# A change to a kernel

A Trainium2 kernel in raw Bass. Each change is traced through the code before it is run; then its result is given, and at the end why.

## The inputs

From the reference program:

~~~python
D_MODEL = 2048
BATCH = 1
SEQ = 256
DEPTH = 1
N_MEM = 256
D_MIX = 2 * D_MODEL
D_SSD = D_MIX // 2
D_SC = D_MIX - D_SSD
SSD_HEADDIM = 64
SSD_HEADS = D_SSD // SSD_HEADDIM
SSD_GROUPS = 4
SSD_STATE = 128
SSD_CONV = 4
SSD_CHUNK = 256
D_XBC = D_SSD + 2 * SSD_GROUPS * SSD_STATE
DT_MIN = 1e-3
DT_MAX = 1e-1
SC_CONV = 3
SC_GROUPS = 16
XA_HEADS = 4
XA_HEADDIM = 128
D_XA = XA_HEADS * XA_HEADDIM
D_FF = ((8 * D_MODEL + 3 * 256 - 1) // (3 * 256)) * 256
NORM_EPS = 1e-5
D_IN_PROJ = D_SSD + D_XBC + SSD_HEADS + 3 * D_SC
IN_SPLITS = [D_SSD,
             D_SSD + D_XBC,
             D_SSD + D_XBC + SSD_HEADS,
             D_SSD + D_XBC + SSD_HEADS + D_SC,
             D_SSD + D_XBC + SSD_HEADS + 2 * D_SC]
CHUNK = 64
Q_BLOCK = 128
HEAD_DIM = 64
N_HEADS_DIFF = D_MODEL // (4 * HEAD_DIM)
N_HEADS_SB = D_MODEL // (4 * HEAD_DIM)
N_HEADS_CH = D_MODEL // (4 * HEAD_DIM)
DIFF_WIDTH = N_HEADS_DIFF * 2 * HEAD_DIM
SB_WIDTH = N_HEADS_SB * HEAD_DIM
def setup_inputs(seed=0):
    out = dict(first_inputs(seed))
    for name, value in second_inputs(seed + 1).items():
        if name != "x":
            out[name + "_2"] = value
    return out
def setup_inputs(seed=0):
    import zlib
    import numpy as np
    out = dict(_drawn_inputs(seed))
    spreads = {}
    factors = {'d_skip': 6.176,
     'ssd_norm': 3.839,
     'sc_norm': 4.28,
     'mem_norm': 8.0,
     'norm_xa': 8.0,
     'norm_ffn': 4.111,
     'lambda_q2_2': 8.0,
     'lambda_k2_2': 7.822,
     'diff_subln_2': 2.747,
     'sb_norm_2': 2.841,
     'ch_norm_2': 2.889,
     'conv_b_2': 7.018,
     'lambda_q1_2': 64.0,
     'lambda_k1_2': 8.0,
     'ffn_norm_2': 3.43}
    for name, (base, spread) in spreads.items():
        noise = np.random.default_rng([zlib.crc32(name.encode()), seed]).standard_normal(out[name].shape)
        drawn = base * np.exp(spread * noise) if base else spread * noise
        out[name] = jnp.asarray(drawn.astype(out[name].dtype))
    for name, factor in factors.items():
        out[name] = (out[name] * factor).astype(out[name].dtype)
    return out
~~~

## The kernel

This version passes the check below. Parts that the changes do not touch are left out, as marked.

~~~python
from contextlib import ExitStack
import numpy as np
import concourse.bass as bass
from concourse import mybir
F32 = mybir.dt.float32
F32R = mybir.dt.float32r
ALU = mybir.AluOpType
ACT = mybir.ActivationFunctionType
AX = mybir.AxisListType.X
P = 128
T = 256
BLK = 128
SUB = 8 * BLK
UNIT = 2 * SUB
NRAW = 3
NW = 4
NEG = -1e30
LN_EXP = 6
PARTS = [(0, 16), (16, 32), (32, 44)]
VEC = [
    ("norm_mix", 16), ("ssd_conv_w", 96), ("ssd_conv_b", 24), ("sc_conv_w", 48), ("sc_norm", 16),
    ("ssd_norm", 16), ("norm_xa", 16), ("mem_norm", 16), ("norm_ffn", 16), ("norm_final", 16),
# ... lines 23 to 26 left out
VOFF = {}
# ... lines 28 to 31 left out
NVEC = _o
# ... lines 33 to 35 left out
def offsets(table):
    out, at = {}, 0
    for name, w in table:
        out[name] = (at, w)
        at += w
    return out, at
C1OFF, NC1 = offsets(C1)
C2OFF, NC2 = offsets(C2)
UNITS = [("w_in", 89), ("w_out", 32), ("w_q", 4), ("w_k", 4), ("w_v", 4), ("w_o", 4), ("ffn", 132),
         ("w_qkv_2", 48), ("w_o_2", 16), ("ffn_2", 132)]
class Bound:
    def matmul(self, *a, **k):
        return lambda e: e.matmul(*a, **k)
    def transpose(self, *a, **k):
        return lambda e: e.transpose(*a, **k)
    def activation(self, out, in_, func, **k):
        self.func = func
        return lambda e: e.activation(out, in_, func, **k)
    def tensor_tensor(self, *a, **k):
        return lambda e: e.tensor_tensor(*a, **k)
    def tensor_scalar(self, *a, **k):
        return lambda e: e.tensor_scalar(*a, **k)
    def scalar_tensor_tensor(self, *a, **k):
        return lambda e: e.scalar_tensor_tensor(*a, **k)
    def tensor_reduce(self, *a, **k):
        return lambda e: e.tensor_reduce(*a, **k)
    def tensor_copy(self, *a, **k):
        return lambda e: e.tensor_copy(*a, **k)
    def reciprocal(self, *a, **k):
        return lambda e: e.reciprocal(*a, **k)
BOUND = Bound()
class Engine:
    def __init__(self, sem):
        self.sem, self.n, self.todo = sem, 0, []
        self.tables = None
    def __call__(self, fn, *waits, sig=True):
# ... lines 72 to 79 left out
        elif BOUND.func == ACT.Silu:
            self.tables = None
        self.todo.append((waits, bound, self.sem if sig else None))
        return (self.sem, self.n)
    def dma(self, out, in_, sem, *waits):
        self.todo.append((waits, lambda e: e.dma_start(out, in_).then_inc(sem, 16), None))
    def play(self, e):
        seen = {}
        for waits, fn, sem in self.todo:
# ... lines 89 to 100 left out
class Pool:
    def __init__(self, bufs):
        self.free = [(b, ()) for b in bufs]
    def get(self):
        return self.free.pop(0)
    def put(self, buf, *toks):
        self.free.append((buf, toks))
class Operand:
    def __init__(self, t):
        self.t = t
        self.tok = [()] * 16
        self.free = ()
    def hi(self, k, n=1):
        return self.t[:, 0, k * T:(k + n) * T]
    def lo(self, k, n=1):
        return self.t[:, 1, k * T:(k + n) * T]
def build(nc, d, out):
    ctx = ExitStack()
    with ctx:
        def sb(name, shape, dt=F32):
            return ctx.enter_context(nc.sbuf_tensor(name, shape, dt))
        def sem(name):
            return ctx.enter_context(nc.semaphore(name))
# ... lines 124 to 126 left out
        X = sb("X", [P, 16 * T])
        H = Operand(sb("H", [P, 2, 16 * T], F32R))
        Y = Operand(sb("Y", [P, 2, 16 * T], F32R))
        CR = sb("CR", [P, 640], F32R)
        ADT = sb("ADT", [P, 4, 32], F32R)
        AR = sb("AR", [P, 17352])
        PS = ctx.enter_context(nc.psum_tensor("PS", [P, 8, 512], F32))
        pe, act, dve, pool, sp = (Engine(sem(n)) for n in ("s_pe", "s_act", "s_dve", "s_pool", "s_sp"))
        s_w = [sem(f"s_w{i}") for i in range(NRAW)]
        s_x = [sem(f"s_x{i}") for i in range(4)]
        s_c, s_v, s_m, s_c2, s_g, s_h, s_out = (sem(n) for n in ("s_c", "s_v", "s_m", "s_c2", "s_g", "s_h", "s_out"))
        def xt(k, n=1):
            return X[:, k * T:(k + n) * T]
        G0 = 12288
# ... lines 141 to 143 left out
        SM = AR[:, g1:g1 + 512]
        g1 += 512
        g_bufs = [AR[:, g1 + 512 * i:g1 + 512 * i + 512] for i in range(6)]
        def col(name, i=0):
            o = VOFF[name][0] + i
            return vec[:, o:o + 1]
        def cst(name):
            o, w = C1OFF[name]
            return c1[:, o:o + w]
# ... lines 153 to 156 left out
        misc = Pool([PS[:, i, :] for i in range(3, 8)])
        tmp = Pool(list(g_bufs))
        order = [(name, i) for name, n in UNITS for i in range(n)]
        n_sub = 2 * len(order)
        hi_tok, lo_tok, done = {}, {}, {}
        state = {"load": 0, "split": 0, "blk": 0}
        def load():
            u = state["load"]
            if u >= len(order):
                return
            state["load"] += 1
            name, i = order[u]
            waits = (lo_tok[2 * (u - NRAW) + 1],) if u >= NRAW else ()
            sp.dma(raw[:, u % NRAW, :], d[name][i], s_w[u % NRAW], *waits)
        def split():
            s = state["split"]
# ... lines 173 to 175 left out
            u = s // 2
            src = raw[:, u % NRAW, (s % 2) * SUB:(s % 2 + 1) * SUB]
            landed = (s_w[u % NRAW], 16 * (u // NRAW + 1))
            used = (done[s - NW],) if s >= NW else ()
            b = s % NW
            hi_tok[s] = act(lambda e: e.activation(whi[:, b, :], src, ACT.Copy), landed, *used)
            lo_tok[s] = dve(lambda e: e.tensor_tensor(wlo[:, b, :], src, whi[:, b, :].bitcast(F32), ALU.subtract),
                            hi_tok[s], landed, *used)
            if s % 2:
                load()
        active, queue = [], []
        room = [3]
        def holding(n, task):
            return n, task
        def step(width=4):
            if queue and len(active) < width and queue[0][0] <= room[0]:
                n, g = queue.pop(0)
                room[0] -= n
                active.append((n, g))
            for n, g in list(active):
                try:
                    next(g)
                except StopIteration:
                    active.remove((n, g))
                    room[0] += n
        def pause(n):
            for _ in range(n):
                yield
        def drain():
            while queue or active:
                step()
        def mm(out_, l, r, start, stop, *waits, sig=False):
            return pe(lambda e: e.matmul(out_, l, r, start=start, stop=stop), *waits, sig=sig)
        def block(width, outs, pairs, first, last, waits):
            b = state["blk"]
            s, o = b // 8, (b % 8) * BLK
            state["blk"] = b + width
            ws = (hi_tok[s], lo_tok[s]) + tuple(waits)
            wh, wl = whi[:, s % NW, o:o + width * BLK], wlo[:, s % NW, o:o + width * BLK]
            end = (b + width) % 8 == 0
            tok = None
            for n, (out_, (xh, xl)) in enumerate(zip(outs, pairs)):
                ops = [(wh, xh), (wh, xl), (wl, xh)] if width == 1 else [(xh, wh), (xl, wh), (xh, wl)]
                for i, (l, r) in enumerate(ops):
                    sig = i == 2 and n == len(outs) - 1 and (end or last)
                    tok = mm(out_, l, r, first and i == 0, last and i == 2, *(ws if n == i == 0 else ()), sig=sig)
            if end:
                done[s] = tok
# ... lines 224 to 227 left out
        def mtiles(op, K, n=2, k0=0):
            bank, free = acc.get()
            for m in range(n):
                for k in range(K):
                    tok = block(1, [bank[:, m * T:(m + 1) * T]], [(op.hi(k0 + k), op.lo(k0 + k))], k == 0, k == K - 1,
                                op.tok[k0 + k] + (free if k == 0 else ()))
            return bank, tok
        def rows(op):
            (b0, f0), (b1, f1) = acc.get(), acc.get()
            for k in range(16):
                tok = block(2, [b0[:, 0:T], b1[:, 0:T]],
                            [(op.hi(k)[:, t * P:(t + 1) * P], op.lo(k)[:, t * P:(t + 1) * P]) for t in range(2)],
                            k == 0, k == 15, op.tok[k] + ((f0 + f1) if k == 0 else ()))
            return (b0, b1), tok
        def halves(op, k, n, src, *waits):
            hi, lo = op.hi(k, n), op.lo(k, n)
            a = act(lambda e: e.activation(hi, src, ACT.Copy), *waits, *op.free)
            b = dve(lambda e: e.tensor_tensor(lo, src, hi.bitcast(F32), ALU.subtract), a, *waits, *op.free)
            for i in range(n):
                op.tok[k + i] = (a, b)
            return b
        def root(dst, ms, scale, eps, *waits):
            a = act(lambda e: e.activation(dst, ms, ACT.Ln, bias=eps, scale=scale), *waits)
            return a, act(lambda e: e.activation(dst, dst, ACT.Exp, scale=-0.5), a)
        class Sum:
            def __init__(self):
                self.buf, self.w = tmp.get()
                self.tok = None
            def add(self, src, *waits):
                if self.tok is None:
                    self.tok = act(lambda e: e.activation(self.buf, src, ACT.Square), *waits, *self.w)
                    return self.tok
                q, w = tmp.get()
                a = act(lambda e: e.activation(q, src, ACT.Square), *waits, *w)
                self.tok = pool(lambda e: e.tensor_tensor(self.buf, self.buf, q, ALU.add), a, self.tok)
                tmp.put(q, self.tok)
                return a
        class Norm:
            def __init__(self, s, eps, r, cols=None, free=()):
                self.s, self.eps, self.r, self.cols, self.free, self.ok = s, eps, r, cols, free, None
            def task(self, lag=4):
                yield from pause(lag)
                s = self.s
                bank, f = misc.get()
                mm(bank[:, 0:T], ones, s.buf[:, 0:T], True, False, s.tok, *f)
                t = mm(bank[:, 0:T], ones, s.buf[:, T:2 * T], False, True, sig=True)
                if self.cols is not None:
                    for i in range(2):
                        mm(bank[:, T + i:T + i + 1], s.buf[:, i * P:(i + 1) * P], ones[:, 0:1], True, False)
                        t = mm(bank[:, T + i:T + i + 1], s.buf[:, T + i * P:T + (i + 1) * P], ones[:, 0:1], False, True,
                               sig=True)
                    root(self.cols, bank[:, T:T + 2], 1.0 / 2048, self.eps, t)
                a, self.ok = root(self.r, bank[:, 0:T], 1.0 / 2048, self.eps, t, *self.free)
                misc.put(bank, a)
                tmp.put(s.buf, t)
        def need(n):
            while n.ok is None:
                step()
            return n.ok
        def both(r):
            return r.unsqueeze(1).to_broadcast([P, 2, T])
        def two(x):
            return x.rearrange("p (a b) -> p a b", a=2)
        def times(dst, src, r, *waits):
            return dve(lambda e: e.tensor_tensor(two(dst), two(src), both(r), ALU.mult), *waits)
        def gained(op, k, src, gain, *waits):
            hi, lo, g = op.hi(k), op.lo(k), col(gain, k) if isinstance(gain, str) else gain[:, k:k + 1]
            a = act(lambda e: e.activation(hi, src, ACT.Copy, scale=g), *waits, *op.free)
            b = dve(lambda e: e.scalar_tensor_tensor(lo, src, g, hi.bitcast(F32), ALU.mult, ALU.subtract), a, *waits, *op.free)
            op.tok[k] = (a, b)
        def load_x(i):
            sp.dma(xt(4 * i, 4), d["x"][:, 4 * i * T:(4 * i + 4) * T], s_x[i])
        act.dma(vec, d["vec"], s_v)
        load_x(0)
        load()
# ... lines 303 to 305 left out
        load()
        act.dma(c1, d["c1"], s_c)
        C_OK, V_OK = (s_c, 16), (s_v, 16)
        split()
        dve(None, V_OK, sig=False)
        act(None, V_OK, sig=False)
# ... lines 312 to 320 left out
        RN, RSQ, RN2 = AR[:, 17096:17352], SM[:, 224:480], SM[:, 224:480]
        sx = Sum()
        nx = Norm(sx, col("eps5"), RN)
        def first_squares():
            for k in range(0, 16, 2):
                sx.add(xt(k, 2), (s_x[k // 4], 16))
                if k % 4:
                    yield
            pe(None, cr2, C_OK, sig=False)
            yield from nx.task(6)
# ... lines 331 to 336 left out
        Z, XS, CB = AR[:, 0:4096], AR[:, 4096:8192], AR[:, 8192:9728]
        def conv(dst, src, taps, bias, waits, width):
            w = [lambda i=i: taps(i) for i in range(width)]
            last = w[width - 1]()
            if bias is None:
                t = dve(lambda e: e.tensor_scalar(dst[:, 0:T], src[:, 0:T], last, None, ALU.mult), *waits)
            else:
                t = dve(lambda e: e.tensor_scalar(dst[:, 0:T], src[:, 0:T], last, bias, ALU.mult, ALU.add), *waits)
            for sh in range(1, width):
                wi = w[width - 1 - sh]()
                t = dve(lambda e, sh=sh, wi=wi: e.scalar_tensor_tensor(
                    dst[:, sh:T], src[:, 0:T - sh], wi, dst[:, sh:T], ALU.mult, ALU.add), t)
            return t
# ... lines 350 to 363 left out
        for j in range(8):
# ... lines 365 to 374 left out
            for i in range(2):
                vt = conv(v[:, i * T:(i + 1) * T], u[:, i * T:(i + 1) * T],
                          lambda n, i=i, j=j: col("sc_conv_w", n * 16 + 2 * j + i), None, (c,) + w, 3)
            tmp.put(u, vt)
            vt = times(v, v, RN, vt)
            bb, tb = mtiles(H, 16)
            vt = dve(lambda e, v=v, bb=bb: e.tensor_tensor(v, bb, v, ALU.mult), tb, vt)
            acc.put(bb, vt)
            queue.append(holding(1, sc_norm(j, v, vt)))
        def xbc(i0, dst, ready, *waits):
            bank, t = mtiles(H, 16)
            u, w = tmp.get()
            t = times(u, bank, RN, t, *w)
            acc.put(bank, t)
            q, w = tmp.get()
            for i in range(2):
                ct = conv(q[:, i * T:(i + 1) * T], u[:, i * T:(i + 1) * T],
                          lambda n, i=i: col("ssd_conv_w", n * 24 + i0 + i), col("ssd_conv_b", i0 + i), (t,) + w, 4)
            tmp.put(u, ct)
            a = act(lambda e: e.activation(dst if dst is not None else q, q, ACT.Silu), ct, *waits)
            if dst is not None:
                tmp.put(q, a)
            return q, a
        for i in range(4):
            _, bc_tok = xbc(16 + 2 * i, Z[:, i * 512:(i + 1) * 512], None)
        BM, CM_ = Z[:, 0:1024], Z[:, 1024:2048]
        cb_tok = [None] * 4
        def cb_task():
            yield from pause(4)
            for g in range(4):
                bank, f = misc.get()
                mm(bank[:, 0:256], BM[:, g * T:g * T + 128], CM_[:, g * T:(g + 1) * T], True, True, bc_tok, *f)
                t = mm(bank[:, 256:384], BM[:, g * T + 128:(g + 1) * T], CM_[:, g * T + 128:(g + 1) * T], True, True, sig=True)
                cb_tok[g] = act(lambda e, g=g, bank=bank: e.activation(CB[:, g * 384:(g + 1) * 384], bank[:, 0:384], ACT.Copy), t)
                misc.put(bank, cb_tok[g])
                yield
        queue.append(holding(0, cb_task()))
        bdt, tdt = mtiles(H, 16, 1)
        dtT = SM[:, 0:64]
        nacs = SM[:, 64:128]
        arow = SM[:, 128:160]
        adt = SM[:, 160:224]
        ssd_ready = []
        def dt_task():
            x, w = tmp.get()
            y, w2 = tmp.get()
            xv, ab, e1, u1 = (q[0:32, :] for q in (x[:, 0:T], x[:, T:2 * T], y[:, 0:T], y[:, T:2 * T]))
            c = dve(lambda e: e.tensor_tensor(xv, bdt[0:32, 0:T], RN[0:32, :], ALU.mult), tdt, *w, *w2)
            acc.put(bdt, c)
            ar = act(lambda e: e.activation(arow, vec[:, VOFF["a_log"][0]:VOFF["a_log"][0] + 32], ACT.Exp))
            c = dve(lambda e: e.tensor_scalar(xv, xv, col("dt_bias")[0:32, :], None, ALU.add), c)
            a = act(lambda e: e.activation(ab, xv, ACT.Abs), c)
            a = act(lambda e: e.activation(e1, ab, ACT.Exp, scale=-1.0), a)
            c1_ = dve(lambda e: e.tensor_scalar(u1, e1, 1.0, None, ALU.add), a)
            a = act(lambda e: e.activation(ab, u1, ACT.Ln), c1_)
            yield from pause(2)
            c = dve(lambda e: e.tensor_scalar(u1, u1, -1.0, None, ALU.add), a)
            m, wm = tmp.get()
            mk, rc = m[0:32, 0:T], m[0:32, T:2 * T]
            c = dve(lambda e: e.tensor_scalar(mk, u1, 0.0, None, ALU.is_equal), c, *wm)
            yield
            k1 = dve(lambda e: e.tensor_tensor(u1, u1, mk, ALU.add), c)
            k2 = dve(lambda e: e.tensor_tensor(ab, ab, mk, ALU.add), c)
            k3 = dve(lambda e: e.reciprocal(rc, u1), k1)
            k4 = dve(lambda e: e.tensor_tensor(ab, ab, e1, ALU.mult), k2)
            k5 = dve(lambda e: e.tensor_tensor(ab, ab, rc, ALU.mult), k3, k4)
            k6 = dve(lambda e: e.scalar_tensor_tensor(xv, xv, 0.0, ab, ALU.max, ALU.add), k5)
            yield from pause(7)
            bank, f = misc.get()
            for t in range(2):
                tt = pe(lambda e, t=t: e.transpose(bank[:, t * 32:(t + 1) * 32], xv[:, t * P:(t + 1) * P], ident[0:32, 0:32]),
                        k6, *f)
            c = dve(lambda e: e.tensor_copy(dtT, bank[:, 0:64]), tt)
            misc.put(bank, c)
            tmp.put(x, tt)
            tmp.put(y, k6)
            tmp.put(m, k6)
            for t in range(2):
                c2 = dve(lambda e, t=t: e.scalar_tensor_tensor(adt[:, t * 32:(t + 1) * 32], dtT[:, t * 32:(t + 1) * 32], -1.0,
                                                                 arow, ALU.mult, ALU.mult), c, ar)
            h = dve(lambda e: e.tensor_copy(ADT[:, 0:2, :], adt), c2)
            l = dve(lambda e: e.tensor_tensor(ADT[:, 2:4, :], adt, ADT[:, 0:2, :].bitcast(F32).rearrange("p a b -> p (a b)"),
                                              ALU.subtract), h)
            yield from pause(3)
            bank, f = misc.get()
            mm(bank[:, 0:32], tri[:, 0:128], adt[:, 0:32], True, True, c2, *f)
            mm(bank[:, 32:64], ones, adt[:, 0:32], True, False)
            t = mm(bank[:, 32:64], tri[:, 0:128], adt[:, 32:64], False, True, sig=True)
            c = dve(lambda e: e.tensor_scalar(nacs, bank[:, 0:64], -1.0, None, ALU.mult), t)
            misc.put(bank, c)
            ssd_ready.extend([c, l])
        queue.append(holding(3, dt_task()))
        xs_tok = [None] * 8
        def xs_task(j, q, a):
            yield from pause(6)
            bank, f = misc.get()
            for t in range(2):
                for i in range(2):
                    tt = pe(lambda e, t=t, i=i: e.transpose(bank[:, t * T + i * P:t * T + (i + 1) * P],
                                                              q[:, i * T + t * P:i * T + (t + 1) * P], ident), a, *f)
            dst = XS.rearrange("p (t n) -> p t n", t=2)[:, :, j * T:(j + 1) * T]
            xs_tok[j] = act(lambda e: e.activation(dst, bank.rearrange("p (t n) -> p t n", t=2), ACT.Copy), tt)
            misc.put(bank, xs_tok[j])
            tmp.put(q, tt)
        for j in range(8):
            q, a = xbc(2 * j, None, None)
            queue.append(holding(0, xs_task(j, q, a)))
        while None in cb_tok:
            step()
# ... lines 484 to 528 left out
        def ssd_group(g):
# ... lines 530 to 533 left out
            for p in range(2):
                q, w = tmp.get()
                a = act(lambda e, p=p, q=q: e.activation(q, zs[p], ACT.Square), z_tok[4 * g + 2 * p], z_tok[4 * g + 2 * p + 1], *w)
                qs.append(q)
            yield from pause(4)
            bank, f = misc.get()
            for n in range(4):
                t = mm(bank[:, 0:T], ones, qs[n // 2][:, (n % 2) * T:(n % 2 + 1) * T], n == 0, n == 3, a, *f, sig=n == 3)
            r = qs[0][:, 0:T]
            a1, rt = root(r, bank[:, 0:T], 1.0 / 512, col("eps5"), t)
            misc.put(bank, a1)
            tmp.put(qs[1], t)
            yield from pause(2)
            while not z_all or len(z_end) < g:
                yield
            for p in range(2):
                for i in range(2):
                    k = 4 * g + 2 * p + i
                    c = dve(lambda e, k=k: e.scalar_tensor_tensor(
                        Z[:, k * T:(k + 1) * T], Z[:, k * T:(k + 1) * T], col("ssd_norm", k), r, ALU.mult, ALU.mult),
                        rt, z_tok[k])
                last = halves(H, 4 * g + 2 * p, 2, zs[p], c)
                yield
            tmp.put(qs[0], c)
            z_end.append(last)
        pair_done, z_all, z_end = [False] * 16, [], []
        for g in range(4):
            for i in range(4):
                queue.append(holding(2, ssd_pair(4 * g + i)))
        for g in range(4):
            queue.append(holding(2, ssd_group(g)))
        for j in range(8):
            bank, t = mtiles(H, 16)
            zj = Z[:, j * 512:(j + 1) * 512]
            c = times(zj, bank, RN, t, *cb_tok)
            acc.put(bank, c)
            a = act(lambda e, zj=zj: e.activation(zj, zj, ACT.Silu), c)
            z_tok[2 * j] = z_tok[2 * j + 1] = a
        H.free = (t,)
        z_all.append(t)
        def residual(bank, t, j, s=None, op=None, gain=None):
            c = dve(lambda e: e.tensor_tensor(xt(2 * j, 2), xt(2 * j, 2), bank, ALU.add), t)
            acc.put(bank, c)
            if op is not None:
                for i in range(2):
                    gained(op, 2 * j + i, xt(2 * j + i), gain, c)
            if s is not None:
                s.add(xt(2 * j, 2), c)
        for j in range(8):
            bank, t = mtiles(Y, 16)
            residual(bank, t, j)
        Y.free = (t,)
        drain()
        act.dma(XS, d["mem"], s_m, t, *[z_tok[i] for i in range(16)])
        mcol = SM[:, 200:202]
        sm = Sum()
        rmb, rmw = tmp.get()
        nm = Norm(sm, col("eps5"), rmb[:, 0:T], mcol, rmw)
        def mem_squares():
            yield from pause(14)
            for k in range(0, 16, 2):
                sm.add(XS[:, k * T:(k + 2) * T], (s_m, 16))
                if k % 4:
                    yield
            yield from nm.task()
        def mem_operand():
            for k in range(16):
                gained(H, k, XS[:, k * T:(k + 1) * T], "mem_norm", (s_m, 16))
                if k % 2:
                    yield
        queue.append(holding(1, mem_squares()))
        sx = Sum()
        for j in range(8):
            bank, t = mtiles(H, 16)
            residual(bank, t, j, sx, Y, "norm_xa")
        H.free = (t,)
        drain()
        nx = Norm(sx, col("eps5"), RN)
        queue.append(holding(0, nx.task()))
        queue.append(holding(0, mem_operand()))
        KT, VM, QT = Z[:, 0:1024], Z[:, 1024:2048], Z[:, 2048:3072]
        for j in range(2):
            bank, t = mtiles(Y, 16)
            dst = QT[:, j * 512:(j + 1) * 512]
            q_tok = dve(lambda e, bank=bank, dst=dst: e.scalar_tensor_tensor(
                two(dst), two(bank), 128.0 ** -0.5, both(RN), ALU.mult, ALU.mult), t, need(nx), *z_end)
            acc.put(bank, q_tok)
        Y.free = (t,)
        drain()
        for j in range(2):
            bank, t = mtiles(H, 16)
            k_tok = times(KT[:, j * 512:(j + 1) * 512], bank, rmb[:, 0:T], t, nm.ok, *z_end)
            acc.put(bank, k_tok)
        tmp.put(rmb, k_tok)
        v_tok = []
        stat = SM[:, 160:192]
        def xa_head(h):
            st = stat[:, 8 * h:8 * h + 8]
            bank, f = misc.get()
            for t in range(2):
                tt = mm(bank[:, t * T:(t + 1) * T], QT[:, h * T + t * P:h * T + (t + 1) * P], KT[:, h * T:(h + 1) * T],
                        True, True, q_tok, k_tok, *f, sig=t == 1)
            yield
            c = dve(lambda e: e.tensor_reduce(st[:, 0:2], bank.rearrange("p (t n) -> p t n", t=2), AX, ALU.max, negate=True), tt)
            yield
            Pb, w = tmp.get()
            for t in range(2):
                a = act(lambda e, t=t: e.activation(Pb[:, t * T:(t + 1) * T], bank[:, t * T:(t + 1) * T], ACT.Exp,
                                                     bias=st[:, t:t + 1], accum_out=st[:, 2 + t:3 + t]), c, *w)
            misc.put(bank, a)
            yield
            c = dve(lambda e: e.reciprocal(st[:, 4:6], st[:, 2:4]), a)
            for t in range(2):
                cn = dve(lambda e, t=t: e.tensor_scalar(Pb[:, t * T:(t + 1) * T], Pb[:, t * T:(t + 1) * T],
                                                        st[:, 4 + t:5 + t], None, ALU.mult), c)
            yield from pause(2)
            bank, f = misc.get()
            for m in range(2):
                for t in range(2):
                    tt = pe(lambda e, m=m, t=t: e.transpose(bank[:, m * T + t * P:m * T + (t + 1) * P],
                                                              Pb[:, t * T + m * P:t * T + (m + 1) * P], ident), cn, *f)
            yield
            PT, w = tmp.get()
            a = act(lambda e: e.activation(PT, bank, ACT.Copy), tt, *w)
            misc.put(bank, a)
            tmp.put(Pb, tt)
            yield from pause(2)
            while len(v_tok) < 4:
                yield
            bank, f = misc.get()
            for m in range(2):
                tt = mm(bank[:, 0:T], VM[:, m * 512 + h * P:m * 512 + (h + 1) * P], PT[:, m * T:(m + 1) * T],
                        m == 0, m == 1, a, *v_tok, *f, sig=m == 1)
            tmp.put(PT, tt)
            misc.put(bank, halves(Y, h, 1, bank[:, 0:T], tt))
        for h in range(4):
            queue.append(holding(1, xa_head(h)))
        for j in range(2):
            banks, t = rows(H)
            for m in range(2):
                v_tok.append(act(lambda e, j=j, m=m, b=banks[m]: e.activation(
                    VM[:, m * 512 + j * T:m * 512 + (j + 1) * T], b[:, 0:T], ACT.Copy, scale=mcol[:, m:m + 1]), t, nm.ok))
                acc.put(banks[m], v_tok[-1])
        H.free = (t,)
        drain()
        c2_free = [t for b, toks in tmp.free if any(b is m for m in mix) for t in toks]
        tmp.free = [x for x in tmp.free if not any(x[0] is m for m in mix)]
        room[0] -= 5
        sx = Sum()
        for j in range(8):
            bank, t = mtiles(Y, 4)
            residual(bank, t, j, sx, H, "norm_ffn")
        Y.free = (t,)
        def ffn(conv2, eps, op, gain):
            s = None
            n = Norm(sx, eps, RN)
            queue.append(holding(0, n.task(5)))
            for a0, a1 in PARTS:
                for j in range(a0, a1, 2):
# ... lines 693 to 724 left out
        def k2(name):
            o, w = C2OFF[name]
            return c2[:, o:o + w]
# ... lines 728 to 732 left out
        scratch = nc.dram_tensor("rel_rows", [8, 512], F32).ap()
# ... lines 734 to 780 left out
        def middle():
            yield from n1.task(3)
            for k in range(16):
                c = dve(lambda e, k=k: e.scalar_tensor_tensor(xt(k), xt(k), col("norm_final", k), RN, ALU.mult, ALU.mult),
                        n1.ok, *H.tok[k])
                if k % 2:
                    s2.add(xt(k - 1, 2), c)
                    yield
            yield from n2.task(6)
            c = dve(lambda e: e.tensor_tensor(RN, RN, RN2, ALU.mult), n2.ok, c)
            rr.append(dve(lambda e: e.tensor_tensor(SM[:, 496:498], SM[:, 496:498], SM[:, 498:500], ALU.mult), c))
        queue.append(holding(1, middle()))
        QA, KA, VA = AR[:, 0:2048], AR[:, 2048:4096], AR[:, 4096:6144]
        QB, KB, VB = AR[:, 6144:7168], AR[:, 7168:8192], AR[:, 8192:9216]
        QC, KC, VC = AR[:, 0:1024], AR[:, 1024:2048], AR[:, 2048:3072]
        HK = AR[:, 3072:5120]
        def qk(dq, dk, n, *waits, slopes=(1.0,) * 8):
            todo = [(dst, sc, j) for dst, sc in ((dq, 0.125), (dk, 1.0)) for j in range(n // 2)]
            late = 0 if rr else 2
            banks = []
            for i, (dst, sc, j) in enumerate(todo):
                banks.append(mtiles(H, 16))
                if i < late:
                    continue
                while not rr:
                    step()
                for dst, sc, j in todo[0:i + 1] if i == late else [todo[i]]:
                    bank, t = banks.pop(0)
                    for h in (2 * j, 2 * j + 1):
                        o = h * T
                        s_ = sc / slopes[h] if dst is dq else sc
                        b_ = dve(lambda e: e.scalar_tensor_tensor(dst[:, o:o + T], bank[:, o % 512:o % 512 + T], s_, RN,
                                                                  ALU.mult, ALU.mult), t, rr[0], *waits)
                    acc.put(bank, b_)
            return b_, t
        def values(dv, n, *waits):
            for j in range(n // 2):
                banks, t = rows(H)
                for m in range(2):
                    a = act(lambda e, j=j, m=m, b=banks[m]: e.activation(
                        dv[:, m * n * P + j * T:m * n * P + (j + 1) * T], b[:, 0:T], ACT.Copy,
                        scale=SM[:, 496 + m:497 + m]), t, rr[0], *waits)
                    acc.put(banks[m], a)
            return a, t
        slopes = [2.0 ** -(h + 1) for h in range(8)]
        a_tok, t = qk(QA, KA, 8, slopes=slopes)
        def scaled(o_bank, tt, mat, scale, eps, gain, tile, *waits):
            q, w = tmp.get()
            a = act(lambda e: e.activation(q[:, 0:T], o_bank[:, 0:T], ACT.Square), tt, *w, *waits)
            yield from pause(2)
            bank, f = misc.get()
            t = mm(bank[:, 0:T], mat, q[:, 0:T], True, True, a, *f, sig=True)
            yield
            a1, rt = root(q[:, T:2 * T], bank[:, 0:T], scale, eps, t)
            misc.put(bank, a1)
            yield from pause(2)
            c = dve(lambda e: e.scalar_tensor_tensor(q[:, 0:T], o_bank[:, 0:T], gain, q[:, T:2 * T], ALU.mult, ALU.mult), rt)
            misc.put(o_bank, c)
            yield
            tmp.put(q, halves(Y, tile, 1, q[:, 0:T], c))
        def turn(heads):
            banks = []
            for Wb, wt in heads:
                bank, f = misc.get()
                for o, s in ((0, 0), (128, 128), (256, 256)):
                    tt = pe(lambda e, o=o, s=s: e.transpose(bank[:, o:o + 128], Wb[:, s:s + 128], ident), wt, *f)
                banks.append((bank, tt))
            yield
            turned = []
            for (Wb, wt), (bank, tt) in zip(heads, banks):
                WT, w = tmp.get()
                a = act(lambda e: e.activation(WT[:, 0:384], bank[:, 0:384], ACT.Copy), tt, *w)
                misc.put(bank, a)
                tmp.put(Wb, tt)
                turned.append((WT, a))
            yield from pause(2)
            return turned
        def diff_head(h):
            st = SM[:, 16 + 16 * h:32 + 16 * h]
            Ps = []
            for c in range(2):
                bank, f = misc.get()
                lo_, hi_ = 64 * c, 64 * c + 64
                mm(bank[:, 0:384], Ir, Dr, True, False, dr_tok[0], *f)
                mm(bank[:, 0:128], QA[lo_:hi_, h * T:h * T + 128], KA[lo_:hi_, h * T:h * T + 128], False, False, a_tok)
                tt = mm(bank[:, 128:384], QA[lo_:hi_, h * T + 128:(h + 1) * T], KA[lo_:hi_, h * T:(h + 1) * T],
                        False, True, sig=True)
                yield
                for o, n, i in ((0, 128, 0), (128, 256, 1)):
                    cm = dve(lambda e, o=o, n=n, i=i, bank=bank, c=c: e.tensor_reduce(
                        st[:, 2 * c + i:2 * c + i + 1], bank[:, o:o + n], AX, ALU.max, negate=True), tt)
                cm = dve(lambda e: e.tensor_scalar(st[:, 2 * c:2 * c + 2], st[:, 2 * c:2 * c + 2], slopes[h], None, ALU.mult), cm)
                yield
                Pb, w = tmp.get()
                for o, n, i in ((0, 128, 0), (128, 256, 1)):
                    a = act(lambda e, o=o, n=n, i=i, bank=bank, c=c, Pb=Pb: e.activation(
                        Pb[:, o:o + n], bank[:, o:o + n], ACT.Exp, bias=st[:, 2 * c + i:2 * c + i + 1], scale=slopes[h],
                        accum_out=st[:, 4 + 2 * c + i:5 + 2 * c + i]), cm, *w)
                misc.put(bank, a)
                Ps.append(Pb)
                yield
            r = dve(lambda e: e.reciprocal(st[:, 8:12], st[:, 4:8]), a)
            r0 = dve(lambda e: e.tensor_scalar(st[:, 8:10], st[:, 8:10], inv, None, ALU.mult), r, *lam_ok)
            r1 = dve(lambda e: e.tensor_scalar(st[:, 10:12], st[:, 10:12], nlam, None, ALU.mult), r)
            for o, n, i in ((0, 128, 0), (128, 256, 1)):
                m = dve(lambda e, o=o, n=n, i=i: e.tensor_scalar(Ps[1][:, o:o + n], Ps[1][:, o:o + n],
                                                                 st[:, 10 + i:11 + i], None, ALU.mult), r1)
                wt = dve(lambda e, o=o, n=n, i=i: e.scalar_tensor_tensor(
                    Ps[0][:, o:o + n], Ps[0][:, o:o + n], st[:, 8 + i:9 + i], Ps[1][:, o:o + n], ALU.mult, ALU.add), m, r0)
            tmp.put(Ps[1], wt)
            yield from pause(3)
            WT, a = (yield from turn([(Ps[0], wt)]))[0]
            while not av_tok:
                yield
            bank, f = misc.get()
            mm(bank[:, 0:T], VA[:, h * P:(h + 1) * P], WT[:, 0:256], True, False, a, av_tok[0], *f)
            tt = mm(bank[:, 128:256], VA[:, 1024 + h * P:1024 + (h + 1) * P], WT[:, 256:384], False, True, sig=True)
            tmp.put(WT, tt)
            pv_tok.append(tt)
            yield from scaled(bank, tt, ones, 1.0 / 128, eps_a, gain_a, h, *lam_ok)
        pv_tok = []
        for h in range(8):
            queue.append(holding(2, diff_head(h)))
        av_tok = []
        av_tok.append(values(VA, 8)[0])
        b_tok, t = qk(QB, KB, 4)
        NM, CMk, TRI2, BD, J = k2("nm"), k2("cm"), k2("tri2"), k2("bd"), k2("flip")
        bv_tok, cv_tok = [], []
        def stick_pair(i):
            heads = []
            for p in range(2):
                lo_, hi_ = 64 * p, 64 * p + 64
                bank, f = misc.get()
                mm(bank[:, 0:256], KB[lo_:hi_, i * T:i * T + 128], QB[lo_:hi_, i * T:(i + 1) * T], True, True, b_tok, *f)
                tt = mm(bank[:, 256:384], KB[lo_:hi_, i * T + 128:(i + 1) * T], QB[lo_:hi_, i * T + 128:(i + 1) * T],
# ... lines 916 to 919 left out
            for bank, tt in banks:
# ... lines 921 to 925 left out
                heads.append((z, q, c))
            yield from pause(2)
            for z, q, c in heads:
                a0 = act(lambda e: e.activation(q[:, 0:384], q[:, 0:384], ACT.Exp, scale=-1.0), c)
# ... lines 930 to 973 left out
            yield from scaled(o_bank, tt, BD, 1.0 / 64, col("eps6"), col("sb_norm_2", i), 8 + i)
        def band_pair(i):
            heads = []
            for p in range(2):
                h = 2 * i + p
                lo_, hi_ = 64 * p, 64 * p + 64
                bank, f = misc.get()
                hk_ = HK[:, h * T:(h + 1) * T]
                mm(bank[:, 0:128], J, hk_[:, 128:256], True, False, (s_h, 16), *f)
                mm(bank[:, 0:128], QC[lo_:hi_, i * T:i * T + 128], KC[lo_:hi_, i * T:i * T + 128], False, False, c_tok)
                mm(bank[:, 64:128], Ir, MCr, False, True, mc_tok[0])
                mm(bank[:, 128:384], J, hk_, True, False)
                mm(bank[:, 128:384], QC[lo_:hi_, i * T + 128:(i + 1) * T], KC[lo_:hi_, i * T:(i + 1) * T], False, False)
                tt = mm(bank[:, 320:384], Ir, MCr, False, True, sig=True)
                heads.append((bank, tt))
            yield
            banks, heads = heads, []
            for p, (bank, tt) in enumerate(banks):
                st = SM[:, 96 + 16 * (2 * i + p):112 + 16 * (2 * i + p)]
                for o, n, k in ((0, 128, 0), (128, 256, 1)):
                    cm = dve(lambda e: e.tensor_reduce(st[:, k:k + 1], bank[:, o:o + n], AX, ALU.max, negate=True), tt)
                heads.append((bank, st, cm))
            yield from pause(2)
            banks, heads = heads, []
            for bank, st, cm in banks:
                Pb, w = tmp.get()
                for o, n, k in ((0, 128, 0), (128, 256, 1)):
                    a = act(lambda e: e.activation(Pb[:, o:o + n], bank[:, o:o + n], ACT.Exp, bias=st[:, k:k + 1],
                                                   accum_out=st[:, 2 + k:3 + k]), cm, *w)
                misc.put(bank, a)
                heads.append((Pb, st, a))
            yield from pause(2)
            wts = []
            for Pb, st, a in heads:
                r = dve(lambda e: e.reciprocal(st[:, 4:6], st[:, 2:4]), a)
                for o, n, k in ((0, 128, 0), (128, 256, 1)):
                    wt = dve(lambda e: e.tensor_scalar(Pb[:, o:o + n], Pb[:, o:o + n], st[:, 4 + k:5 + k], None, ALU.mult), r)
                wts.append(wt)
            yield from pause(3)
            turned = yield from turn([(Pb, wt) for (Pb, st, a), wt in zip(heads, wts)])
            while not cv_tok:
                yield
            o_bank, f = misc.get()
            for p, (WT, a) in enumerate(turned):
                h = 2 * i + p
                o = o_bank[64 * p:64 * p + 64, 0:T]
                mm(o, VC[:, h * 64:h * 64 + 64], WT[:, 0:256], True, False, a, cv_tok[0], *f)
                tt = mm(o[:, 128:256], VC[:, 512 + h * 64:512 + h * 64 + 64], WT[:, 256:384], False, True, sig=True)
                tmp.put(WT, tt)
            yield from scaled(o_bank, tt, BD, 1.0 / 64, col("eps6"), col("ch_norm_2", i), 12 + i)
        for i in range(4):
            queue.append(holding(4, stick_pair(i)))
        bv_tok.append(values(VB, 4)[0])
        while len(pv_tok) < 8:
            step()
        act.dma(HK.rearrange("p (h n) -> p h n", h=8), hank_src, s_h, *pv_tok, (s_g, 32))
        c_tok, t = qk(QC, KC, 4, *pv_tok)
        for i in range(4):
            queue.append(holding(3, band_pair(i)))
        c_last, t = values(VC, 4, *pv_tok)
        cv_tok.append(c_last)
        H.free = (t,)
        for j in range(8):
            bank, t = mtiles(Y, 8)
            residual(bank, t, j)
        drain()
        sx = Sum()
        for j in range(8):
            bank, t = mtiles(Y, 8, 2, 8)
            residual(bank, t, j, sx, H, "ffn_norm_2")
        Y.free = (t,)
        sx = ffn(True, col("eps6"), None, None)
        outs = 0
        nx = Norm(sx, col("eps6"), RN)
        for _ in nx.task():
            pass
        for k in range(16):
            c = dve(lambda e, k=k: e.scalar_tensor_tensor(xt(k), xt(k), col("final_norm_2", k), RN, ALU.mult, ALU.mult), nx.ok)
            if k % 4 == 3:
                sp.dma(out[:, (k - 3) * T:(k + 1) * T], xt(k - 3, 4), s_out, c)
                outs += 16
        sp(None, (s_out, outs), (s_g, 32), (s_h, 16), sig=False)
        assert state["blk"] == 16 * len(order), (state, len(order))
        with nc.Block() as blk:
            @blk.sync
            def _(e):
                sp.play(e)
            @blk.scalar
            def _(e):
                act.play(e)
            @blk.vector
            def _(e):
                dve.play(e)
            @blk.gpsimd
            def _(e):
                pool.play(e)
            @blk.tensor
            def _(e):
                pe.play(e)
def tiles(w):
    k, n = w.shape
    return w.reshape(k // P, P, n // P, P).transpose(2, 0, 1, 3).reshape(-1, P, P)
def wide(w):
    k, n = w.shape
    return w.reshape(k // P, P, n // T, 2, P).transpose(2, 0, 3, 1, 4).reshape(-1, P, P)
def units(*blocks):
    b = np.concatenate(blocks)
    return np.ascontiguousarray(b.reshape(-1, 16, P, P).transpose(0, 2, 1, 3)).reshape(-1, P, UNIT)
def pairs(*ws):
    n = ws[0].shape[1]
    return [tiles(w[:, c:c + T]) for c in range(0, n, T) for w in ws]
def ffn_units(gate, up, down):
    out = []
    for a0, a1 in PARTS:
        out += pairs(gate[:, a0 * P:a1 * P], up[:, a0 * P:a1 * P])
        out.append(tiles(down[a0 * P:a1 * P]))
    return units(*out)
def columns(v):
    return np.ascontiguousarray(v.reshape(-1, P).T)
# ... lines 1093 to 1112 left out
    def fm(x):
        return np.ascontiguousarray(x.reshape(T, 16, P).transpose(2, 1, 0)).reshape(P, 16 * T)
# ... lines 1115 to 1143 left out
def kernel(**inputs):
# ... lines 1145 to 1150 left out
    for name, v in d.items():
        arrays[f"in_{name}"] = v
        aps[name] = nc.dram_tensor(f"in_{name}", v.shape, _mybir.dt.float32, kind="ExternalInput").ap()
    out = nc.dram_tensor("out_0", [P, 16 * T], _mybir.dt.float32, kind="ExternalOutput").ap()
# ... lines 1155 to 1159 left out
~~~

## The check

Each version is built for the chip and then run in the instruction-level simulator with its race detector on. The run must end, and the outputs must be finite and agree with the reference within bounds. A version can fail by a data race, a semaphore race, a deadlock, NaN or inf, wrong values, a read of memory that it has not written, or a refusal by the build. The simulator fills memory that was never written with NaN and refuses most reads of bytes that still belong to an earlier tile.

## Change 1, to the kernel above

~~~diff
--- before.py
+++ after.py
@@ -185,12 +185,15 @@
                 load()
         active, queue = [], []
         room = [3]
-        def holding(n, task):
-            return n, task
+        def holding(n, task, apart=1):
+            return n, task, apart
+        since = [0]
         def step(width=4):
-            if queue and len(active) < width and queue[0][0] <= room[0]:
-                n, g = queue.pop(0)
+            since[0] += 1
+            if queue and len(active) < width and queue[0][0] <= room[0] and queue[0][2] <= since[0]:
+                n, g, _ = queue.pop(0)
                 room[0] -= n
+                since[0] = 0
                 active.append((n, g))
             for n, g in list(active):
                 try:
@@ -271,15 +274,23 @@
                 bank, f = misc.get()
                 mm(bank[:, 0:T], ones, s.buf[:, 0:T], True, False, s.tok, *f)
                 t = mm(bank[:, 0:T], ones, s.buf[:, T:2 * T], False, True, sig=True)
+                f = ()
                 if self.cols is not None:
                     for i in range(2):
                         mm(bank[:, T + i:T + i + 1], s.buf[:, i * P:(i + 1) * P], ones[:, 0:1], True, False)
                         t = mm(bank[:, T + i:T + i + 1], s.buf[:, T + i * P:T + (i + 1) * P], ones[:, 0:1], False, True,
                                sig=True)
-                    root(self.cols, bank[:, T:T + 2], 1.0 / 2048, self.eps, t)
-                a, self.ok = root(self.r, bank[:, 0:T], 1.0 / 2048, self.eps, t, *self.free)
-                misc.put(bank, a)
-                tmp.put(s.buf, t)
+                    f = self.refined(self.cols, s.buf[:, 0:2], s.buf[:, 2:4], bank[:, T:T + 2], t)
+                c, self.ok = self.refined(self.r, s.buf[:, 0:T], s.buf[:, T:2 * T], bank[:, 0:T], t, *f, *self.free)
+                misc.put(bank, c)
+                tmp.put(s.buf, self.ok)
+            def refined(self, r, m, u, bank, *waits):
+                u = u[:, 0:m.shape[-1]]
+                c = dve(lambda e: e.tensor_scalar(m, bank, 1.0 / 2048, self.eps, ALU.mult, ALU.add), *waits)
+                a, b = root(r, m, 1.0, 0.0, c, *waits)
+                k = dve(lambda e: e.scalar_tensor_tensor(u, r, -0.5, m, ALU.mult, ALU.mult), b)
+                k = dve(lambda e: e.tensor_tensor(u, u, r, ALU.mult), k)
+                return c, dve(lambda e: e.scalar_tensor_tensor(r, u, 1.5, r, ALU.add, ALU.mult), k)
         def need(n):
             while n.ok is None:
                 step()
@@ -400,7 +411,7 @@
         BM, CM_ = Z[:, 0:1024], Z[:, 1024:2048]
         cb_tok = [None] * 4
         def cb_task():
-            yield from pause(4)
+            yield from pause(6)
             for g in range(4):
                 bank, f = misc.get()
                 mm(bank[:, 0:256], BM[:, g * T:g * T + 128], CM_[:, g * T:(g + 1) * T], True, True, bc_tok, *f)
@@ -455,7 +466,7 @@
             h = dve(lambda e: e.tensor_copy(ADT[:, 0:2, :], adt), c2)
             l = dve(lambda e: e.tensor_tensor(ADT[:, 2:4, :], adt, ADT[:, 0:2, :].bitcast(F32).rearrange("p a b -> p (a b)"),
                                               ALU.subtract), h)
-            yield from pause(3)
+            yield from pause(7)
             bank, f = misc.get()
             mm(bank[:, 0:32], tri[:, 0:128], adt[:, 0:32], True, True, c2, *f)
             mm(bank[:, 32:64], ones, adt[:, 0:32], True, False)
@@ -552,6 +563,7 @@
                     c = dve(lambda e, k=k: e.scalar_tensor_tensor(
                         Z[:, k * T:(k + 1) * T], Z[:, k * T:(k + 1) * T], col("ssd_norm", k), r, ALU.mult, ALU.mult),
                         rt, z_tok[k])
+                yield
                 last = halves(H, 4 * g + 2 * p, 2, zs[p], c)
                 yield
             tmp.put(qs[0], c)
@@ -609,7 +621,7 @@
         H.free = (t,)
         drain()
         nx = Norm(sx, col("eps5"), RN)
-        queue.append(holding(0, nx.task()))
+        queue.append(holding(0, nx.task(5)))
         queue.append(holding(0, mem_operand()))
         KT, VM, QT = Z[:, 0:1024], Z[:, 1024:2048], Z[:, 2048:3072]
         for j in range(2):
@@ -629,6 +641,7 @@
         stat = SM[:, 160:192]
         def xa_head(h):
             st = stat[:, 8 * h:8 * h + 8]
+            yield
             bank, f = misc.get()
             for t in range(2):
                 tt = mm(bank[:, t * T:(t + 1) * T], QT[:, h * T + t * P:h * T + (t + 1) * P], KT[:, h * T:(h + 1) * T],
@@ -660,6 +673,7 @@
             yield from pause(2)
             while len(v_tok) < 4:
                 yield
+            yield
             bank, f = misc.get()
             for m in range(2):
                 tt = mm(bank[:, 0:T], VM[:, m * 512 + h * P:m * 512 + (h + 1) * P], PT[:, m * T:(m + 1) * T],
@@ -824,6 +838,7 @@
             return a, t
         slopes = [2.0 ** -(h + 1) for h in range(8)]
         a_tok, t = qk(QA, KA, 8, slopes=slopes)
+        room[0] += 3
         def scaled(o_bank, tt, mat, scale, eps, gain, tile, *waits):
             q, w = tmp.get()
             a = act(lambda e: e.activation(q[:, 0:T], o_bank[:, 0:T], ACT.Square), tt, *w, *waits)
@@ -857,6 +872,7 @@
             return turned
         def diff_head(h):
             st = SM[:, 16 + 16 * h:32 + 16 * h]
+            late = False
             Ps = []
             for c in range(2):
                 bank, f = misc.get()
@@ -891,7 +907,10 @@
             yield from pause(3)
             WT, a = (yield from turn([(Ps[0], wt)]))[0]
             while not av_tok:
-                yield
+                late = True
+                yield
+            if late:
+                yield from pause(1 + 3 * h)
             bank, f = misc.get()
             mm(bank[:, 0:T], VA[:, h * P:(h + 1) * P], WT[:, 0:256], True, False, a, av_tok[0], *f)
             tt = mm(bank[:, 128:256], VA[:, 1024 + h * P:1024 + (h + 1) * P], WT[:, 256:384], False, True, sig=True)
@@ -900,7 +919,7 @@
             yield from scaled(bank, tt, ones, 1.0 / 128, eps_a, gain_a, h, *lam_ok)
         pv_tok = []
         for h in range(8):
-            queue.append(holding(2, diff_head(h)))
+            queue.append(holding(2, diff_head(h), 5))
         av_tok = []
         av_tok.append(values(VA, 8)[0])
         b_tok, t = qk(QB, KB, 4)
@@ -1022,14 +1041,14 @@
                 tmp.put(WT, tt)
             yield from scaled(o_bank, tt, BD, 1.0 / 64, col("eps6"), col("ch_norm_2", i), 12 + i)
         for i in range(4):
-            queue.append(holding(4, stick_pair(i)))
+            queue.append(holding(4, stick_pair(i), 8))
         bv_tok.append(values(VB, 4)[0])
         while len(pv_tok) < 8:
             step()
         act.dma(HK.rearrange("p (h n) -> p h n", h=8), hank_src, s_h, *pv_tok, (s_g, 32))
         c_tok, t = qk(QC, KC, 4, *pv_tok)
         for i in range(4):
-            queue.append(holding(3, band_pair(i)))
+            queue.append(holding(3, band_pair(i), 8))
         c_last, t = values(VC, 4, *pv_tok)
         cv_tok.append(c_last)
         H.free = (t,)
@@ -1037,6 +1056,7 @@
             bank, t = mtiles(Y, 8)
             residual(bank, t, j)
         drain()
+        room[0] -= 3
         sx = Sum()
         for j in range(8):
             bank, t = mtiles(Y, 8, 2, 8)
@@ -1047,10 +1067,16 @@
         nx = Norm(sx, col("eps6"), RN)
         for _ in nx.task():
             pass
+        early = {}
+        for k in range(0, 16, 4):
+            early[k] = pool(lambda e: e.tensor_scalar(xt(k), xt(k), col("final_norm_2", k), None, ALU.mult), nx.s.tok, V_OK)
         for k in range(16):
-            c = dve(lambda e, k=k: e.scalar_tensor_tensor(xt(k), xt(k), col("final_norm_2", k), RN, ALU.mult, ALU.mult), nx.ok)
+            if k % 4 == 0:
+                p = pool(lambda e: e.tensor_tensor(xt(k), xt(k), RN, ALU.mult), nx.ok, early[k])
+            else:
+                c = dve(lambda e: e.scalar_tensor_tensor(xt(k), xt(k), col("final_norm_2", k), RN, ALU.mult, ALU.mult), nx.ok)
             if k % 4 == 3:
-                sp.dma(out[:, (k - 3) * T:(k + 1) * T], xt(k - 3, 4), s_out, c)
+                sp.dma(out[:, (k - 3) * T:(k + 1) * T], xt(k - 3, 4), s_out, c, p)
                 outs += 16
         sp(None, (s_out, outs), (s_g, 32), (s_h, 16), sig=False)
         assert state["blk"] == 16 * len(order), (state, len(order))
~~~

### Trace

1. Diff in order.
 - `holding`/`step`: a third tuple field `apart`, plus a counter `since`.
 - `Norm.task`: root split into `refined` (DVE, ACT, DVE), using `s.buf` as scratch.
 - `cb_task` pause 4→6, second `dt_task` pause 3→7, one more yield in `ssd_group`, `nx.task(5)`, two more yields in `xa_head`.
 - `room[0] += 3` after `qk(QA, KA...)`, `-= 3` after the later drain.
 - `diff_head`: `late` and `pause(1 + 3 * h)`; `apart` 5 for diff, 8 for stick and band.
 - Tail: X tiles 0, 4, 8, 12 are scaled on Pool in two instructions; the DMA also waits `p`.

2. Scheduler. Every printed `queue.append` goes through `holding`, so the unpack `n, g, _` fits. With `apart=1`, `since[0]` is at least 1 after the increment, so default tasks start as before. With 5 or 8, each `step` adds one, and `drain` keeps stepping while the queue is non-empty. No stall arises from the counter.

3. `refined` without cols. Once PE token `t` fires, DVE writes `m = s.buf[:, 0:T]` from the bank. PE was the last reader of `s.buf`, and `t` covers it. ACT takes Ln of `m` into `r`, then Exp in place, waiting `c` and then `a`. DVE computes `u = (r*-0.5)*m` after `b`, then `u*r` after `k`, then `(u+1.5)*r`. That is r(1.5 − 0.5·m·r²), the Newton step for m^-1/2. Every same-engine read after write carries a token, which the Trainium skill demands on the Vector engine.

4. Operands: an immediate 1/2048 with a `[P,1]` pointer `eps`, one PSUM tensor input, SBUF output. All are legal on VectorE. Is `eps` present for DVE? `dve(None, V_OK, sig=False)` precedes. The bias 0.0 matches the default value in other activations.

5. With cols: `m = s.buf[:,0:2]`, `u = s.buf[:,2:4]`, trimmed to width 2. The second call overwrites columns 0..3. Could it overtake the first? It receives `*f`, the first call's `c` and final token, so it cannot. The final token follows ACT's Ln read of `m` through `b`.

6. Release: the bank is read only by the two `c` instructions, the second ordered after the first, so `misc.put(bank, c)` covers both. `s.buf` is read last by the final DVE steps, and `tmp.put(s.buf, self.ok)` covers them. `rmb` carries `self.free` into both `c` and the Ln.

7. Consumers of `ok` now get a DVE token. `v_tok` on ACT reads `mcol` and waits `nm.ok`, which comes after the cols result on the same semaphore. `k_tok` waits `nm.ok`, `middle` waits `n1.ok` and `n2.ok`, and QT uses `need(nx)`. First-layer and ffn readers of RN sit partly in left-out lines; the printed ones are DVE instructions. `mcol` at SM 200:202 overlaps old `adt` 160:224; the PE readers precede `t`, and the DVE readers precede `c`.

8. Longer pauses. `cb_task` takes and returns its bank within one step. `dt_task` has already returned x, y and m before the longer pause, so only its room count is held longer, and `xs_task` needs 0. Could the width of 4 hold `xs_task` back and keep `q` buffers out? cb needs about 10 steps, dt about 17, and an xs about 7; cb, dt and two xs fit. The stepping rate of `block` is left out.

9. `ssd_group` yields between `c` and `halves`; `c` is kept in the generator and passed as a wait. `q` returns after both trips. `xa_head` yields before taking a bank and after the `v_tok` loop, holding at most one bank. Four heads give 4 of 5 banks.

10. Room. `stick_pair` asks for 4 in the passing code, so room was at least 4 there, though initial 3 plus and minus adjustments are only partly printed. The value after `+= 3`, and the number of buffers then in `tmp`, cannot be formed from printed lines. Printed main code from there to the next drain (`values`, `qk`, `residual` with `s=None`) takes no `tmp` buffer, so a reserve of three kept for main code is idle. If room was 4 with 7 buffers, 7 against 7 is exact. `middle` has ended by then, since `rr` is appended in its last statement. The `-= 3` comes after `drain`, before `Sum()`.

11. Misc banks, five. A `diff_head` holds one bank while scoring and one in `turn`; in `scaled` it holds `o_bank` until just before the last yield, and a second for one yield. Can three heads need 6? Starts are 5 steps apart, and those stalled on `av_tok` resume after 1, 4 and 7 extra steps for h = 0, 1, 2, so the one-step double holdings miss each other. Peak is 4, and two coinciding would give 5. A `band_pair` holds 2 at each stage; beside a stick pair (partly left out) that leaves 3, with starts 8 apart.

12. `diff_head` buffers: Ps[0], Ps[1]; then WT with Ps[0]; then q alone. Peak 2 equals its holding. `band_pair`: two Pb, one extra in `turn`, makes 3.

13. Concurrency and memory. Can band and diff meet in SM? Diff uses 16..144, band 96..224. Band is queued after `len(pv_tok) == 8`, and `c_tok` rests on `*pv_tok`, each following the head's last use of `st`. QC, HK and VC carry `*pv_tok` too, or the DMA behind them.

14. Is `Y.tok[0..7]` set before `mtiles(Y, 8)` is traced? After the eighth `pv_tok` a head needs about 6 more steps, while `qk(QC...)` and `values(VC...)` run many blocks. The late pause falls before `pv_tok.append`, so it does not shorten this margin.

15. Tail. `early[k]` waits `nx.s.tok`, a Pool token after the last square add; each add waited for its ACT Square, which waited for the DVE residual. So X's writers and readers are finished. `V_OK` covers the gain. Closures bind at the call, as `qk` already relies on. `p` waits `nx.ok` and `early[k]`. At k=3 the DMA waits `c` (covers 1, 2, 3) and `p` (covers 0); at k=15, `p` is from 12. Operands are SBUF only, legal on GpSimd. The product order x·g·r differs only by rounding.

16. Weighing. No printed line shows a missing wait. The riskiest new access is the Pool write of X before the norm is ready, closed by `nx.s.tok`; next is overwriting `s.buf`, closed by `t` and `*f`. What stays open is `tmp` or `misc` running out in a stick/band overlap, resting on unprinted lines. The forecast is a pass.

Verdict before the run: it passes the check (chance of passing: 84 in 100).

### Result

The version passed the check.

## Why change 1 passed

A near version failed with a data race:

~~~text
RaceCondition: Single-core race (core 0)
WRITE(AR) without proper synchronization with prior op READ(AR) which is DVE instruction #672, but this WRITE is only synchronized with DVE instructions through #671.
Prior Instruction I-6031 : DVE TensorScalarPtr wait:S[s_dve]>=671 out=[dt.float32@AR_set+13708:[[17352, 128], [1, 2]]] in=[dt.float32@AR_set+14022:[[17352, 128], [1, 2]], 1.5, dt.float32@AR_set+13708:[[17352, 128], [1, 2]]] op0=AluOpType.add reverse0=False op1=AluOpType.mult reverse1=False apply_transpose=False is_tensor_scalar_addr=False is_scalar_tensor_tensor=True is_tensor_tensor_scan=False negate_second_output=False  update:S[s_dve]++1
[cut]
~~~

From that version to this one:

~~~diff
--- before.py
+++ after.py
@@ -275,4 +275,5 @@
                 mm(bank[:, 0:T], ones, s.buf[:, 0:T], True, False, s.tok, *f)
                 t = mm(bank[:, 0:T], ones, s.buf[:, T:2 * T], False, True, sig=True)
+                f = ()
                 if self.cols is not None:
                     for i in range(2):
@@ -280,6 +281,6 @@
                         t = mm(bank[:, T + i:T + i + 1], s.buf[:, T + i * P:T + (i + 1) * P], ones[:, 0:1], False, True,
                                sig=True)
-                    self.refined(self.cols, s.buf[:, 0:2], s.buf[:, 2:4], bank[:, T:T + 2], t)
-                c, self.ok = self.refined(self.r, s.buf[:, 0:T], s.buf[:, T:2 * T], bank[:, 0:T], t, *self.free)
+                    f = self.refined(self.cols, s.buf[:, 0:2], s.buf[:, 2:4], bank[:, T:T + 2], t)
+                c, self.ok = self.refined(self.r, s.buf[:, 0:T], s.buf[:, T:2 * T], bank[:, 0:T], t, *f, *self.free)
                 misc.put(bank, c)
                 tmp.put(s.buf, self.ok)
~~~

The change lets `Norm.task` use `s.buf` as scratch, and when `cols` is given it uses it twice. The cols call keeps `u` in `s.buf[:, 2:4]`. The next call's first instruction writes `m = s.buf[:, 0:T]`, columns 0 to 255, over it.

In the near version that write waited only for `t` and `*self.free`. `t` covers PE's reads of the squares, but not DVE #672, the cols call's last instruction. The message fits: #672 waits for 671, reads 14022 with constant 1.5 (`u`), and reads and writes 13708 (`mcol`, SM columns 200 and 201). With SM at 13508, the first `tmp` buffer starts at 14020, so 14022 is its column 2. The racing write is cut from the message; likely it is the next call's `tensor_scalar` into `m`.

This version keeps the returned pair as `f` and passes `*f`, whose last token is #672's own. `f = ()` also stops the bank's pool tokens from being passed again and serves norms without `cols`.

The rule comes from the message, for two DVE instructions as here: a write must be synchronized with DVE instructions through the earlier read, even on one engine. The Trainium skill measures stale same-engine reads after writes on DVE; for a write after a read it gives no such measurement. The near version on a chip: not run.

The trace in hindsight. The forecast was right. Step 5 decided it: it found the overwritten columns and closed them with `*f`, the very wait missing from the near version. Step 16 ranked the Pool write of X above it.

Step 11 is false in "A `band_pair` holds 2 at each stage": it holds 2 while scoring, up to 2 in `turn`, none between the exponentials and `turn`, 1 from `o_bank` on, and 2 for one yield in `scaled`. Its "Peak is 4" is a bound for three heads.

Step 1 miscounts in "second `dt_task` pause 3→7": it is the third `pause` call in `dt_task`, after `pause(2)` and `pause(7)`; nothing later rests on the count.

Steps 7, 8, 10 and 11 rested partly on left-out lines, and step 10's 4 and 7 are a guess. The pass settles the doubts about room, `tmp` and `misc` running out.

To carry over. When a helper that uses part of a shared buffer as scratch is called twice on that buffer, check that the second call's first write waits for the first call's last read, even when both run on the Vector engine.
